# A change to a kernel

A Trainium2 kernel in Tile. Each change is traced through the code before it is run; then its result is given, and at the end why.

## The inputs

From the reference program:

~~~python
D_MODEL = 2048
BATCH = 1
SEQ = 256
DEPTH = 2
N_HEADS = 16
HEAD_DIM = 128
N_KV_HEADS = 4
Q_GROUP = N_HEADS // N_KV_HEADS
ATT_WIDTH = N_HEADS * HEAD_DIM
KV_WIDTH = N_KV_HEADS * HEAD_DIM
MOBA_BLOCK = 256
MOBA_TOPK = 3
Q_CHUNK = 128
SWA_WINDOW = 128
SWA_BLOCK = 128
NUM_BUCKETS = 32
MAX_DISTANCE = 128
D_FF = 5504
CONV_WIDTH = 3
N_A_LAYERS = DEPTH // 2
N_B_LAYERS = DEPTH - N_A_LAYERS
ALPHA = (2.0 * DEPTH) ** 0.25
BETA = (8.0 * DEPTH) ** -0.25
LN_EPS = 1e-5
NEG = -1e30
kernel_name = "yoco_moba_swa_convffn_deepnorm"
_drawn_inputs = setup_inputs
def setup_inputs(seed: int = 0) -> dict:
    key = jax.random.key(seed)
    ks = jax.random.split(key, 16)
    f32 = jnp.float32
    nrm = lambda k, shape, s: jax.random.normal(k, shape, f32) * s
    x = nrm(ks[0], (BATCH, SEQ, D_MODEL), 1.0)
    rel_bias = nrm(ks[1], (NUM_BUCKETS, N_HEADS), 0.5)
    qkv_scale = jnp.concatenate([jnp.ones((2 * ATT_WIDTH,), f32), jnp.full((ATT_WIDTH,), BETA, f32)])
    moba_w_qkv = nrm(ks[2], (N_A_LAYERS, D_MODEL, 3 * ATT_WIDTH), D_MODEL ** -0.5) * qkv_scale
    moba_w_o = nrm(ks[3], (N_A_LAYERS, ATT_WIDTH, D_MODEL), BETA * ATT_WIDTH ** -0.5)
    kv_scale = jnp.concatenate([jnp.ones((KV_WIDTH,), f32), jnp.full((KV_WIDTH,), BETA, f32)])
    swa_w_kv = nrm(ks[4], (D_MODEL, 2 * KV_WIDTH), D_MODEL ** -0.5) * kv_scale
    swa_w_q = nrm(ks[5], (N_B_LAYERS, D_MODEL, ATT_WIDTH), D_MODEL ** -0.5)
    swa_sinks = nrm(ks[6], (N_B_LAYERS, N_HEADS), 1.0)
    swa_w_o = nrm(ks[7], (N_B_LAYERS, ATT_WIDTH, D_MODEL), BETA * ATT_WIDTH ** -0.5)
    ffn_w_up = nrm(ks[8], (DEPTH, D_MODEL, 2 * D_FF), D_MODEL ** -0.5)
    ffn_conv_w = nrm(ks[9], (DEPTH, CONV_WIDTH, 2 * D_FF), CONV_WIDTH ** -0.5)
    ffn_conv_b = nrm(ks[10], (DEPTH, 2 * D_FF), 0.01)
    ffn_w_down = nrm(ks[11], (DEPTH, D_FF, D_MODEL), BETA * D_FF ** -0.5)
    ln_g = 1.0 + nrm(ks[12], (DEPTH, 2, D_MODEL), 0.02)
    ln_b = nrm(ks[13], (DEPTH, 2, D_MODEL), 0.02)
    return {"x": x, "rel_bias": rel_bias, "moba_w_qkv": moba_w_qkv, "moba_w_o": moba_w_o,
            "swa_w_kv": swa_w_kv, "swa_w_q": swa_w_q, "swa_sinks": swa_sinks, "swa_w_o": swa_w_o,
            "ffn_w_up": ffn_w_up, "ffn_conv_w": ffn_conv_w, "ffn_conv_b": ffn_conv_b,
            "ffn_w_down": ffn_w_down, "ln_g": ln_g, "ln_b": ln_b}
def setup_inputs(seed=0):
    import zlib
    import numpy as np
    out = dict(_drawn_inputs(seed))
    spreads = {}
    factors = {'swa_sinks': 25.728, 'ffn_conv_b': 8.0, 'rel_bias': 2.822, 'swa_w_q': 2.747}
    for name, (base, spread) in spreads.items():
        noise = np.random.default_rng([zlib.crc32(name.encode()), seed]).standard_normal(out[name].shape)
        drawn = base * np.exp(spread * noise) if base else spread * noise
        out[name] = __import__('jax').numpy.asarray(drawn.astype(out[name].dtype))
    for name, factor in factors.items():
        out[name] = (out[name] * factor).astype(out[name].dtype)
    return out
~~~

## The kernel

This version passes the check below.

~~~python
import math
from contextlib import ExitStack
import numpy as np
import concourse.bass as bass
import concourse.tile as tile
from concourse import mybir
from concourse.masks import make_identity
from concourse._compat import with_exitstack
F32 = mybir.dt.float32
F32R = mybir.dt.float32r
AF = mybir.ActivationFunctionType
ALU = mybir.AluOpType
AX = mybir.AxisListType
P = 128
T = 256
D = 2048
KB = D // P
NH = 16
KVH = 4
GRP = NH // KVH
DFF = 5504
FT = DFF // P
NCH = D // 512
NBUCKET = 32
MAXD = 128
WINDOW = 128
ALPHA = math.sqrt(2.0)
EPS = 1e-5
NEG = -1e30
SCALE = P ** -0.5
UL = 384
RAW_BUFS = 4
HALF_BUFS = 4
AHEAD = HALF_BUFS - 1
HW = 1024
@with_exitstack
def trunk(ctx: ExitStack, tc: tile.TileContext, wst, xT_in, x_in, relb, onehot, umask, sinks, conv, ln_g, ln_b, out):
    nc = tc.nc
    ctx.enter_context(tc.manual_schedule())
    const = ctx.enter_context(tc.tile_pool(name="const", bufs=1))
    wpool = ctx.enter_context(tc.tile_pool(name="wpool", bufs=RAW_BUFS))
    spool = ctx.enter_context(tc.tile_pool(name="spool", bufs=HALF_BUFS))
    psum = ctx.enter_context(tc.tile_pool(name="psum", bufs=4, space=bass.MemoryType.PSUM))
    dram = ctx.enter_context(tc.tile_pool(name="dram", bufs=1, space=bass.MemoryType.DRAM))
    stat = ctx.enter_context(tc.tile_pool(name="stat", bufs=4))
    gbp = ctx.enter_context(tc.tile_pool(name="gbp", bufs=1))
    n_halves = wst.shape[0]
    raws, halves = {}, {}
    todo = {"load": 0, "split": 0}
    def load_weights():
        u = todo["load"]
        if u < n_halves:
            raws[u] = wpool.tile([P, HW], F32, name="raw")
            nc.sync.dma_start(raws[u], wst[u])
            todo["load"] += 1
    def split_upto(i):
        while todo["split"] <= min(i, n_halves - 1):
            s = todo["split"]
            r = raws.pop(s)
            wh = spool.tile([P, HW], F32R, name="wh")
            wl = spool.tile([P, HW], F32R, name="wl")
            nc.scalar.activation(wh, r, AF.Copy)
            nc.vector.tensor_tensor(out=wl, in0=r, in1=wh.bitcast(F32), op=ALU.subtract)
            halves[s] = (wh, wl)
            todo["split"] += 1
            load_weights()
    slot = {"now": 0}
    agenda = {}
    def at(s, f, *a):
        agenda.setdefault(max(s, slot["now"]), []).append((f, a))
    def step():
        for f, a in agenda.pop(slot["now"], []):
            f(*a)
        slot["now"] += 1
    def flush():
        while agenda:
            step()
    nexth = {"i": 0}
    def take(ahead=AHEAD):
        i = nexth["i"]
        nexth["i"] += 1
        split_upto(i + ahead)
        return halves.pop(i)
    xT = const.tile([P, KB, 2 * T], F32R, name="xT")
    res = const.tile([P, 2, D], F32, name="res")
    with tc.tile_pool(name="x0", bufs=1) as x0p:
        xc = x0p.tile([P, KB, T], F32, name="xc")
        for k0, k1 in ((0, 2), (2, 4), (4, 8), (8, 12), (12, 16)):
            nc.sync.dma_start(xc[:, k0:k1], xT_in[:, k0:k1, :])
            if todo["load"] < RAW_BUFS:
                load_weights()
            nc.scalar.activation(xT[:, k0:k1, 0:T], xc[:, k0:k1], AF.Copy)
            nc.vector.tensor_tensor(out=xT[:, k0:k1, T:2 * T], in0=xc[:, k0:k1],
                                    in1=xT[:, k0:k1, 0:T].bitcast(F32), op=ALU.subtract)
            if k0 < 8:
                split_upto(todo["split"])
    def load_residual():
        for t in range(2):
            nc.gpsimd.dma_start(res[:, t, :], x_in[t * P:(t + 1) * P, :])
    at(24, load_residual)
    ident = const.tile([P, P], F32, name="ident")
    make_identity(nc, ident)
    eps = const.tile([P, 1], F32, name="eps")
    nc.vector.memset(eps, EPS)
    sk = const.tile([P, NH], F32, name="sk")
    nc.gpsimd.dma_start(sk, bass.AP(tensor=sinks.tensor, offset=sinks.offset, ap=[[0, P], [1, NH]]))
    nsk = const.tile([P, NH], F32, name="nsk")
    nc.vector.tensor_scalar(nsk, sk, -1.0, None, op0=ALU.mult)
    junk = const.tile([P, 1], F32, name="junk")
    ud = dram.tile([2, NH, UL], F32, name="ud")
    band = dram.tile([2, NH, P, 2 * P], F32, name="band")
    with tc.tile_pool(name="up", bufs=1) as up:
        rb = up.tile([NBUCKET, NH], F32, name="rb")
        nc.gpsimd.dma_start(rb, relb)
        oh = up.tile([NBUCKET, UL], F32, name="oh")
        nc.gpsimd.dma_start(oh, onehot)
        um = up.tile([NH, 2, UL], F32, name="um")
        nc.gpsimd.dma_start(um, umask)
        pu = psum.tile([P, 512], F32, name="at")
        nc.tensor.matmul(pu[:NH, :UL], rb, oh, start=True, stop=True)
        us = up.tile([NH, 2, UL], F32, name="us")
        for l in range(2):
            nc.vector.tensor_tensor(out=us[:, l], in0=pu[:NH, :UL], in1=um[:, l], op=ALU.add)
            nc.gpsimd.dma_start(ud[l], us[:, l])
    def spread_bias(l, h0, h1):
        a = ud[l, h0:h1, :]
        nc.gpsimd.dma_start(band[l, h0:h1], bass.AP(tensor=a.tensor, offset=a.offset + P - 1,
                                                    ap=[[UL, h1 - h0], [-1, P], [1, 2 * P]]))
    def load_bias(bias, l, h0, h1):
        nc.gpsimd.dma_start(bias[:, h0:h1, :], band[l, h0:h1].rearrange("h q j -> q h j"))
    def ws_unit(acc, ordered=True):
        def cols(w, j):
            return w[:, j * P:(j + 1) * P]
        o = acc[:, 0:T]
        if not ordered:
            pair = [take(AHEAD - i) for i in range(2)]
            for k in range(KB):
                wh, wl = pair[k // 8]
                nc.tensor.matmul(o, cols(wh, k % 8), xT[:, k, 0:T], start=(k == 0), stop=False)
                nc.tensor.matmul(o, cols(wl, k % 8), xT[:, k, 0:T], start=False, stop=False)
            for k in range(KB):
                nc.tensor.matmul(o, cols(pair[k // 8][0], k % 8), xT[:, k, T:2 * T], start=False, stop=(k == KB - 1))
            for i in range(2):
                step()
            return
        for hf in range(2):
            wh, wl = take()
            for j in range(8):
                k = hf * 8 + j
                nc.tensor.matmul(acc, cols(wh, j), xT[:, k, :], start=(k == 0), stop=False)
                nc.tensor.matmul(o, cols(wl, j), xT[:, k, 0:T], start=False, stop=(k == KB - 1))
            step()
    class Moving:
        def __init__(self, src, nk):
            self.src, self.nk, self.half, self.pos = src, nk, None, 0
        def block(self, ahead=AHEAD):
            if self.pos % 2 == 0:
                self.half = take(ahead)
            j = self.pos % 2
            self.pos += 1
            return [w[:, j * 512:(j + 1) * 512] for w in self.half]
        def mm(self, acc, k, t, wh, wl):
            sh = self.src[:, k, t * P:(t + 1) * P]
            sl = self.src[:, k, T + t * P:T + (t + 1) * P]
            nc.tensor.matmul(acc, sh, wh, start=(k == 0), stop=False)
            nc.tensor.matmul(acc, sh, wl, start=False, stop=False)
            nc.tensor.matmul(acc, sl, wh, start=False, stop=(k == self.nk - 1))
        def tilewise(self, accs, k, n, done):
            blocks = [self.block(AHEAD - i // 2) for i in range(n)]
            for t in range(2):
                for i, (wh, wl) in enumerate(blocks):
                    self.mm(accs[t], k + i, t, wh, wl)
                    if t and i % 2:
                        split_upto(nexth["i"] + i // 2)
                        step()
                done(t)
        def chunk(self, accs, early=None, late=None):
            k = 0
            if early:
                k = 2 * HALF_BUFS
                self.tilewise(accs, 0, k, early)
            last = min(2 * HALF_BUFS, self.nk) if late else 0
            if last:
                last -= (self.pos + self.nk - k - last) % 2
            while k < self.nk - last:
                wh, wl = self.block()
                for t in range(2):
                    self.mm(accs[t], k, t, wh, wl)
                k += 1
                if self.pos % 2 == 0:
                    step()
            if late:
                self.tilewise(accs, k, last, late)
    def acc_tile():
        return psum.tile([P, 512], F32, name="acc")
    def project_out(src, nk, li, after, preload):
        mv = Moving(src, nk)
        stats = stat.tile([P, 2, NCH, 6], F32, name="stats", bufs=1)
        gb = gbp.tile([P, 2, D], F32, name="gb")
        for i, a in enumerate((ln_g, ln_b)):
            nc.gpsimd.dma_start(gb[:, i], bass.AP(tensor=a.tensor, offset=a.offset + li * D, ap=[[0, P], [1, D]]))
        ag, rs = {}, {}
        def evac(n, t, acc):
            z = res[:, t, n * 512:(n + 1) * 512]
            nc.vector.scalar_tensor_tensor(z, z, ALPHA, acc, op0=ALU.mult, op1=ALU.add)
            nc.vector.bn_stats(stats[:, t, n, :], z)
        def moments(t):
            ag[t] = stat.tile([P, 2], F32, name="ag")
            nc.vector.bn_aggr(ag[t], stats[:, t, :, :])
            sd = stat.tile([P, 1], F32, name="sd")
            nc.scalar.activation(sd, ag[t][:, 1:2], AF.Sqrt, bias=eps, scale=1.0)
            if t:
                nc.scalar.activation(junk, eps, preload)
            rs[t] = stat.tile([P, 1], F32, name="rs")
            return sd
        def norm(t, c):
            cs = slice(c * 512, (c + 1) * 512)
            z = res[:, t, cs]
            nc.vector.scalar_tensor_tensor(z, z, ag[t][:, 0:1], gb[:, 0, cs], op0=ALU.subtract, op1=ALU.mult)
            nc.vector.scalar_tensor_tensor(z, z, rs[t], gb[:, 1, cs], op0=ALU.mult, op1=ALU.add)
            if not after:
                nc.sync.dma_start(out[t * P:(t + 1) * P, cs], z)
        def turn(t, c):
            pt = psum.tile([P, 512], F32, name="at")
            for j in range(4):
                k = 4 * c + j
                nc.tensor.transpose(pt[:, j * P:(j + 1) * P], res[:, t, k * P:(k + 1) * P], ident)
            nc.scalar.activation(xT[:, 4 * c:4 * c + 4, t * P:(t + 1) * P],
                                 pt.rearrange("p (a b) -> p a b", a=4), AF.Copy)
            return pt
        def low(t, c, pt):
            nc.vector.tensor_tensor(out=xT[:, 4 * c:4 * c + 4, T + t * P:T + (t + 1) * P],
                                    in0=pt.rearrange("p (a b) -> p a b", a=4),
                                    in1=xT[:, 4 * c:4 * c + 4, t * P:(t + 1) * P].bitcast(F32), op=ALU.subtract)
        def late(t):
            evac(NCH - 1, t, accs[t])
            if t == 0 or not after:
                sd = moments(t)
                nc.vector.reciprocal(rs[t], sd)
                for c in range(NCH):
                    norm(t, c)
                return
            pts = [turn(0, c) for c in range(2)]
            sd = moments(1)
            for c in range(2):
                low(0, c, pts[c])
            nc.vector.reciprocal(rs[1], sd)
            pts += [turn(0, c) for c in range(2, NCH)]
            norm(1, 0)
            low(0, 2, pts[2])
            norm(1, 1)
            low(0, 3, pts[3])
            norm(1, 2)
            norm(1, 3)
        for n in range(NCH):
            accs = [acc_tile(), acc_tile()]
            if n < NCH - 1:
                mv.chunk(accs)
                for t in range(2):
                    evac(n, t, accs[t])
            else:
                nc.scalar.activation(junk, eps, AF.Sqrt)
                mv.chunk(accs, late=late)
        def rest():
            pts = [turn(1, c) for c in range(NCH)]
            for c in range(NCH):
                low(1, c, pts[c])
        return rest
    def attention(pool, l, h, qk, vt, kT, bias, oT, s0):
        S = {}
        def scores():
            ps = psum.tile([P, 512], F32, name="at")
            nc.tensor.matmul(ps[:, 0:P], qk[:, 0:P], kT[:, 0:P], start=True, stop=True)
            nc.tensor.matmul(ps[:, P:3 * P], qk[:, P:2 * P], kT[:, 0:2 * P], start=True, stop=True)
            L = pool.tile([P, 3 * P], F32, name="L", bufs=3)
            nc.vector.scalar_tensor_tensor(L[:, 0:P], ps[:, 0:P], SCALE, bias[:, h, P:2 * P], op0=ALU.mult, op1=ALU.add)
            nc.vector.scalar_tensor_tensor(L[:, P:3 * P], ps[:, P:3 * P], SCALE, bias[:, h, :], op0=ALU.mult, op1=ALU.add)
            nm = stat.tile([P, 2], F32, name="nm")
            nc.vector.reduce_max(nm[:, 0:1], L[:, 0:P], axis=AX.X, negate=True)
            nc.vector.reduce_max(nm[:, 1:2], L[:, P:3 * P], axis=AX.X, negate=True)
            if l:
                nc.vector.tensor_scalar(nm, nm, nsk[:, h:h + 1], None, op0=ALU.min)
            sm = stat.tile([P, 2], F32, name="sm")
            nc.scalar.activation(L[:, 0:P], L[:, 0:P], AF.Exp, bias=nm[:, 0:1], scale=1.0, accum_out=sm[:, 0:1])
            nc.scalar.activation(L[:, P:3 * P], L[:, P:3 * P], AF.Exp, bias=nm[:, 1:2], scale=1.0, accum_out=sm[:, 1:2])
            if l:
                es = stat.tile([P, 2], F32, name="es")
                nc.scalar.activation(es, nm, AF.Exp, bias=sk[:, h:h + 1], scale=1.0)
                nc.vector.tensor_tensor(out=sm, in0=sm, in1=es, op=ALU.add)
            rs = stat.tile([P, 2], F32, name="rsm")
            nc.vector.reciprocal(rs, sm)
            nc.vector.tensor_scalar(L[:, 0:P], L[:, 0:P], rs[:, 0:1], None, op0=ALU.mult)
            nc.vector.tensor_scalar(L[:, P:3 * P], L[:, P:3 * P], rs[:, 1:2], None, op0=ALU.mult)
            S["L"] = L
        def transposes():
            pt = psum.tile([P, 512], F32, name="at")
            for j in range(3):
                nc.tensor.transpose(pt[:, j * P:(j + 1) * P], S["L"][:, j * P:(j + 1) * P], ident)
            PT = pool.tile([P, 3 * P], F32, name="PT", bufs=3)
            nc.scalar.activation(PT, pt[:, 0:3 * P], AF.Copy)
            S["PT"] = PT
        def values():
            po = psum.tile([P, 512], F32, name="at")
            PT = S["PT"]
            nc.tensor.matmul(po[:, 0:T], vt[:, 0, :], PT[:, 0:T], start=True, stop=False)
            nc.tensor.matmul(po[:, P:T], vt[:, 1, :], PT[:, T:T + P], start=False, stop=True)
            nc.scalar.activation(oT[:, h, 0:T], po[:, 0:T], AF.Copy)
            nc.vector.tensor_tensor(out=oT[:, h, T:2 * T], in0=po[:, 0:T], in1=oT[:, h, 0:T].bitcast(F32),
                                    op=ALU.subtract)
        at(s0 + 1, scores)
        at(s0 + 3, transposes)
        at(s0 + 4, values)
    def layer_attention(l, rest):
        with tc.tile_pool(name=f"att{l}", bufs=2) as pool:
            bias = pool.tile([P, NH, 2 * P], F32, name="bias", bufs=1)
            for i, h in enumerate(range(0, NH, 4)):
                at(slot["now"] + (8 - 4 * l) * i, spread_bias, l, h, h + 4)
                at(slot["now"] + (8 - 4 * l) * i, load_bias, bias, l, h, h + 4)
            oT = pool.tile([P, NH, 2 * T], F32R, name="oT", bufs=1)
            def v_group(early=None):
                mv = Moving(xT, KB)
                accs = [acc_tile(), acc_tile()]
                mv.chunk(accs, early=early)
                vt = pool.tile([P, 2, 512], F32, name="vt", bufs=1 if l else 2)
                for t in range(2):
                    nc.scalar.activation(vt[:, t, :], accs[t], AF.Copy)
                return vt
            def feat_unit(name, bufs):
                acc = acc_tile()
                ws_unit(acc)
                o = pool.tile([P, T], F32, name=name, bufs=bufs)
                nc.scalar.activation(o, acc[:, T:2 * T], AF.Copy)
                nc.vector.tensor_tensor(out=o, in0=acc[:, 0:T], in1=o, op=ALU.add)
                return o
            if l == 0:
                for g in range(NH // 4):
                    vt = v_group()
                    for j in range(4):
                        h = 4 * g + j
                        q = feat_unit("qT", 4)
                        k = feat_unit("kT", 4)
                        attention(pool, l, h, q, vt[:, :, j * P:(j + 1) * P], k, bias, oT, slot["now"])
            else:
                vt = v_group(lambda t: rest() if t == 0 else None)
                ks = [feat_unit("kT", KVH) for _ in range(KVH)]
                for h in range(NH):
                    q = feat_unit("qT", 4)
                    j = h // GRP
                    attention(pool, l, h, q, vt[:, :, j * P:(j + 1) * P], ks[j], bias, oT, slot["now"])
            return project_out(oT, NH, 2 * l, True, AF.Gelu_apprx_tanh)
    def layer_ffn(l, rest):
        with tc.tile_pool(name=f"ffn{l}", bufs=2) as pool:
            aT = pool.tile([P, FT, 2 * T], F32R, name="aT", bufs=1)
            cw = pool.tile([P, FT, 2, 4], F32, name="cw", bufs=1)
            nc.gpsimd.dma_start(cw, conv[l])
            rest()
            for i in range(FT):
                a = []
                for s in range(2):
                    first = i == 0 and s == 0
                    acc = acc_tile()
                    ws_unit(acc, not first)
                    w = cw[:, i, s, :]
                    h = acc[:, 0:T]
                    if not first:
                        h = pool.tile([P, T], F32, name="h")
                        nc.scalar.activation(h, acc[:, T:2 * T], AF.Copy)
                        nc.vector.tensor_tensor(out=h, in0=acc[:, 0:T], in1=h, op=ALU.add)
                    c = pool.tile([P, T], F32, name=f"c{s}")
                    nc.scalar.activation(c, h, AF.Identity, bias=w[:, 3:4], scale=w[:, 2:3])
                    nc.vector.scalar_tensor_tensor(c[:, 1:T], h[:, 0:T - 1], w[:, 1:2], c[:, 1:T], op0=ALU.mult, op1=ALU.add)
                    nc.vector.scalar_tensor_tensor(c[:, 2:T], h[:, 0:T - 2], w[:, 0:1], c[:, 2:T], op0=ALU.mult, op1=ALU.add)
                    if s == 0:
                        nc.scalar.activation(c, c, AF.Gelu_apprx_tanh)
                    a.append(c)
                nc.vector.tensor_tensor(out=a[0], in0=a[0], in1=a[1], op=ALU.mult)
                nc.scalar.activation(aT[:, i, 0:T], a[0], AF.Copy)
                nc.vector.tensor_tensor(out=aT[:, i, T:2 * T], in0=a[0], in1=aT[:, i, 0:T].bitcast(F32), op=ALU.subtract)
            return project_out(aT, FT, 2 * l + 1, l == 0, AF.Exp)
    rest = None
    for l in range(2):
        rest = layer_ffn(l, layer_attention(l, rest))
    flush()
def _bucket(d):
    n = np.maximum(d, 0)
    me = NBUCKET // 2
    nf = np.maximum(n, 1).astype(np.float32)
    large = me + (np.log(nf / np.float32(me)) / np.float32(math.log(MAXD / me)) * np.float32(NBUCKET - me)).astype(np.int32)
    return np.where(n < me, n, np.minimum(large, NBUCKET - 1))
def _consts():
    d = 2 * P - 1 - np.arange(UL)
    onehot = (_bucket(d)[None, :] == np.arange(NBUCKET)[:, None]).astype(np.float32)
    m0 = np.where(d >= 0, 0.0, NEG).astype(np.float32)
    m1 = np.where((d >= 0) & (d < WINDOW), 0.0, NEG).astype(np.float32)
    return onehot, np.broadcast_to(np.stack([m0, m1]), (NH, 2, UL)).copy()
def _still(w):
    k, n = w.shape
    return w.reshape(2, k // P // 2, P, n // P, P).transpose(3, 0, 2, 1, 4).reshape(n // P, 2, P, HW)
def _moving(w):
    k, n = w.shape
    b = w.reshape(k // P, P, n // 512, 512).transpose(2, 0, 1, 3).reshape(-1, 2, P, 512)
    return b.transpose(0, 2, 1, 3).reshape(-1, P, HW)
def _stream(w_qkv, w_o0, w_kv, w_q, w_o1, w_up, w_down):
    parts = []
    q, k, v = (w_qkv[:, i * D:(i + 1) * D] for i in range(3))
    for g in range(4):
        c = slice(512 * g, 512 * (g + 1))
        parts.append(_moving(v[:, c]))
        parts.append(np.stack([_still(q[:, c]), _still(k[:, c])], 1).reshape(-1, P, HW))
    def ffn(l):
        up = w_up[l]
        parts.append(np.stack([_still(up[:, :DFF]), _still(up[:, DFF:])], 1).reshape(-1, P, HW))
        parts.append(_moving(w_down[l]))
    parts.append(_moving(w_o0))
    ffn(0)
    parts.append(_moving(w_kv[:, 512:]))
    parts.append(_still(w_kv[:, :512]).reshape(-1, P, HW))
    parts.append(_still(w_q).reshape(-1, P, HW))
    parts.append(_moving(w_o1))
    ffn(1)
    return np.concatenate(parts, 0)
def kernel(**inputs):
    import concourse.bacc as _bacc
    from concourse.bass_utils import run_bass_kernel_spmd as _run
    a = {k: np.asarray(v) for k, v in inputs.items()}
    x = a["x"].reshape(T, D)
    onehot, umask = _consts()
    cv = np.concatenate([a["ffn_conv_w"], a["ffn_conv_b"][:, None, :]], 1)
    cv = cv.reshape(2, 4, 2, FT, P).transpose(0, 4, 3, 2, 1)
    host = {
        "wst": _stream(a["moba_w_qkv"][0], a["moba_w_o"][0], a["swa_w_kv"], a["swa_w_q"][0], a["swa_w_o"][0],
                       a["ffn_w_up"], a["ffn_w_down"]),
        "xT": x.reshape(T, KB, P).transpose(2, 1, 0),
        "x": x,
        "rel_bias": a["rel_bias"],
        "onehot": onehot,
        "umask": umask,
        "sinks": a["swa_sinks"],
        "conv": cv,
        "ln_g": a["ln_g"].reshape(4, D),
        "ln_b": a["ln_b"].reshape(4, D),
    }
    nc = _bacc.Bacc("TRN2", target_bir_lowering=False, num_devices=1)
    arrays, ap = {}, {}
    for name, v in host.items():
        v = np.ascontiguousarray(v)
        arrays[f"in_{name}_dram"] = v
        ap[name] = nc.dram_tensor(f"in_{name}_dram", v.shape, mybir.dt.from_np(v.dtype), kind="ExternalInput").ap()
    o = nc.dram_tensor("out_0_dram", (T, D), F32, kind="ExternalOutput").ap()
    with tile.TileContext(nc) as tc:
        trunk(tc, ap["wst"], ap["xT"], ap["x"], ap["rel_bias"], ap["onehot"], ap["umask"], ap["sinks"], ap["conv"],
              ap["ln_g"], ap["ln_b"], o)
    r = _run(nc, [arrays], core_ids=[0])
    return r.results[0]["out_0_dram"].reshape(1, T, D)
~~~

## The check

Each version is built for the chip and then run in the instruction-level simulator with its race detector on. The run must end, and the outputs must be finite and agree with the reference within bounds. A version can fail by a data race, a semaphore race, a deadlock, NaN or inf, wrong values, a read of memory that it has not written, or a refusal by the build. The simulator fills memory that was never written with NaN and refuses most reads of bytes that still belong to an earlier tile. Tile gives a tile its slot at its first write; tiles of one tag take their slots in the order in which the code first writes them, while other ready work may be reordered; a deadlock over slots is found when the kernel is built.

## Change 1, to the kernel above

~~~diff
--- before.py
+++ after.py
@@ -34,7 +34,7 @@
 AHEAD = HALF_BUFS - 1
 HW = 1024
 @with_exitstack
-def trunk(ctx: ExitStack, tc: tile.TileContext, wst, xT_in, x_in, relb, onehot, umask, sinks, conv, ln_g, ln_b, out):
+def trunk(ctx: ExitStack, tc: tile.TileContext, wst, xT_in, x_in, relb, onehot, umask, sinks, conv_in, ln_g, ln_b, out):
     nc = tc.nc
     ctx.enter_context(tc.manual_schedule())
     const = ctx.enter_context(tc.tile_pool(name="const", bufs=1))
@@ -65,21 +65,24 @@
             todo["split"] += 1
             load_weights()
     slot = {"now": 0}
-    agenda = {}
-    def at(s, f, *a):
-        agenda.setdefault(max(s, slot["now"]), []).append((f, a))
+    before, behind = {}, {}
+    def at(n, f, *a):
+        before.setdefault(slot["now"] + n, []).append((f, a))
+    def pe_at(n, f, *a):
+        behind.setdefault(slot["now"] + n, []).append((f, a))
+    def run(agenda):
+        for n in sorted(n for n in agenda if n <= slot["now"]):
+            for f, a in agenda.pop(n):
+                f(*a)
     def step():
-        for f, a in agenda.pop(slot["now"], []):
-            f(*a)
+        run(behind)
         slot["now"] += 1
-    def flush():
-        while agenda:
-            step()
     nexth = {"i": 0}
     def take(ahead=AHEAD):
         i = nexth["i"]
         nexth["i"] += 1
         split_upto(i + ahead)
+        run(before)
         return halves.pop(i)
     xT = const.tile([P, KB, 2 * T], F32R, name="xT")
     res = const.tile([P, 2, D], F32, name="res")
@@ -140,8 +143,11 @@
                 nc.tensor.matmul(o, cols(wl, k % 8), xT[:, k, 0:T], start=False, stop=False)
             for k in range(KB):
                 nc.tensor.matmul(o, cols(pair[k // 8][0], k % 8), xT[:, k, T:2 * T], start=False, stop=(k == KB - 1))
-            for i in range(2):
-                step()
+            step()
+            split_upto(nexth["i"])
+            run(before)
+            step()
+            split_upto(nexth["i"] + 1)
             return
         for hf in range(2):
             wh, wl = take()
@@ -171,8 +177,9 @@
                 for i, (wh, wl) in enumerate(blocks):
                     self.mm(accs[t], k + i, t, wh, wl)
                     if t and i % 2:
+                        step()
                         split_upto(nexth["i"] + i // 2)
-                        step()
+                        run(before)
                 done(t)
         def chunk(self, accs, early=None, late=None):
             k = 0
@@ -257,7 +264,7 @@
             if n < NCH - 1:
                 mv.chunk(accs)
                 for t in range(2):
-                    evac(n, t, accs[t])
+                    at(0, evac, n, t, accs[t])
             else:
                 nc.scalar.activation(junk, eps, AF.Sqrt)
                 mv.chunk(accs, late=late)
@@ -266,71 +273,83 @@
             for c in range(NCH):
                 low(1, c, pts[c])
         return rest
-    def attention(pool, l, h, qk, vt, kT, bias, oT, s0):
+    def attention(pool, l, h, qT, vt, kT, bias, oT):
+        at_tile = lambda: psum.tile([P, 512], F32, name="at")
+        L = pool.tile([P, 3 * P], F32, name="L", bufs=3)
+        PT = pool.tile([P, 3 * P], F32, name="PT", bufs=3)
+        nm = stat.tile([P, 2], F32, name="nm")
         S = {}
+        tiles = ((0, slice(0, P)), (1, slice(P, 3 * P)))
         def scores():
-            ps = psum.tile([P, 512], F32, name="at")
-            nc.tensor.matmul(ps[:, 0:P], qk[:, 0:P], kT[:, 0:P], start=True, stop=True)
-            nc.tensor.matmul(ps[:, P:3 * P], qk[:, P:2 * P], kT[:, 0:2 * P], start=True, stop=True)
-            L = pool.tile([P, 3 * P], F32, name="L", bufs=3)
-            nc.vector.scalar_tensor_tensor(L[:, 0:P], ps[:, 0:P], SCALE, bias[:, h, P:2 * P], op0=ALU.mult, op1=ALU.add)
-            nc.vector.scalar_tensor_tensor(L[:, P:3 * P], ps[:, P:3 * P], SCALE, bias[:, h, :], op0=ALU.mult, op1=ALU.add)
-            nm = stat.tile([P, 2], F32, name="nm")
-            nc.vector.reduce_max(nm[:, 0:1], L[:, 0:P], axis=AX.X, negate=True)
-            nc.vector.reduce_max(nm[:, 1:2], L[:, P:3 * P], axis=AX.X, negate=True)
+            S["ps"] = ps = at_tile()
+            nc.tensor.matmul(ps[:, 0:P], qT[:, 0:P], kT[:, 0:P], start=True, stop=True)
+            nc.tensor.matmul(ps[:, P:3 * P], qT[:, P:T], kT[:, 0:T], start=True, stop=True)
+        def logits():
+            for t, c in tiles:
+                nc.vector.scalar_tensor_tensor(L[:, c], S["ps"][:, c], SCALE, bias[:, h, (1 - t) * P:2 * P],
+                                               op0=ALU.mult, op1=ALU.add)
+                nc.vector.reduce_max(nm[:, t:t + 1], L[:, c], axis=AX.X, negate=True)
             if l:
                 nc.vector.tensor_scalar(nm, nm, nsk[:, h:h + 1], None, op0=ALU.min)
+        def softmax():
             sm = stat.tile([P, 2], F32, name="sm")
-            nc.scalar.activation(L[:, 0:P], L[:, 0:P], AF.Exp, bias=nm[:, 0:1], scale=1.0, accum_out=sm[:, 0:1])
-            nc.scalar.activation(L[:, P:3 * P], L[:, P:3 * P], AF.Exp, bias=nm[:, 1:2], scale=1.0, accum_out=sm[:, 1:2])
+            for t, c in tiles:
+                nc.scalar.activation(L[:, c], L[:, c], AF.Exp, bias=nm[:, t:t + 1], scale=1.0, accum_out=sm[:, t:t + 1])
             if l:
                 es = stat.tile([P, 2], F32, name="es")
                 nc.scalar.activation(es, nm, AF.Exp, bias=sk[:, h:h + 1], scale=1.0)
                 nc.vector.tensor_tensor(out=sm, in0=sm, in1=es, op=ALU.add)
             rs = stat.tile([P, 2], F32, name="rsm")
             nc.vector.reciprocal(rs, sm)
-            nc.vector.tensor_scalar(L[:, 0:P], L[:, 0:P], rs[:, 0:1], None, op0=ALU.mult)
-            nc.vector.tensor_scalar(L[:, P:3 * P], L[:, P:3 * P], rs[:, 1:2], None, op0=ALU.mult)
-            S["L"] = L
+            for t, c in tiles:
+                nc.vector.tensor_scalar(L[:, c], L[:, c], rs[:, t:t + 1], None, op0=ALU.mult)
         def transposes():
-            pt = psum.tile([P, 512], F32, name="at")
+            S["pt"] = pt = at_tile()
             for j in range(3):
-                nc.tensor.transpose(pt[:, j * P:(j + 1) * P], S["L"][:, j * P:(j + 1) * P], ident)
-            PT = pool.tile([P, 3 * P], F32, name="PT", bufs=3)
-            nc.scalar.activation(PT, pt[:, 0:3 * P], AF.Copy)
-            S["PT"] = PT
+                nc.tensor.transpose(pt[:, j * P:(j + 1) * P], L[:, j * P:(j + 1) * P], ident)
+        def probabilities():
+            nc.scalar.activation(PT, S["pt"][:, 0:3 * P], AF.Copy)
         def values():
-            po = psum.tile([P, 512], F32, name="at")
-            PT = S["PT"]
+            S["po"] = po = at_tile()
             nc.tensor.matmul(po[:, 0:T], vt[:, 0, :], PT[:, 0:T], start=True, stop=False)
             nc.tensor.matmul(po[:, P:T], vt[:, 1, :], PT[:, T:T + P], start=False, stop=True)
+        def outputs():
+            po = S["po"]
             nc.scalar.activation(oT[:, h, 0:T], po[:, 0:T], AF.Copy)
             nc.vector.tensor_tensor(out=oT[:, h, T:2 * T], in0=po[:, 0:T], in1=oT[:, h, 0:T].bitcast(F32),
                                     op=ALU.subtract)
-        at(s0 + 1, scores)
-        at(s0 + 3, transposes)
-        at(s0 + 4, values)
+        pe_at(0, scores)
+        at(1, logits)
+        at(2, softmax)
+        pe_at(2, transposes)
+        at(3, probabilities)
+        pe_at(3, values)
+        at(4, outputs)
     def layer_attention(l, rest):
         with tc.tile_pool(name=f"att{l}", bufs=2) as pool:
             bias = pool.tile([P, NH, 2 * P], F32, name="bias", bufs=1)
             for i, h in enumerate(range(0, NH, 4)):
-                at(slot["now"] + (8 - 4 * l) * i, spread_bias, l, h, h + 4)
-                at(slot["now"] + (8 - 4 * l) * i, load_bias, bias, l, h, h + 4)
+                at((8 - 4 * l) * i, spread_bias, l, h, h + 4)
+                at((8 - 4 * l) * i, load_bias, bias, l, h, h + 4)
             oT = pool.tile([P, NH, 2 * T], F32R, name="oT", bufs=1)
             def v_group(early=None):
                 mv = Moving(xT, KB)
                 accs = [acc_tile(), acc_tile()]
                 mv.chunk(accs, early=early)
                 vt = pool.tile([P, 2, 512], F32, name="vt", bufs=1 if l else 2)
-                for t in range(2):
-                    nc.scalar.activation(vt[:, t, :], accs[t], AF.Copy)
+                def evac():
+                    for t in range(2):
+                        nc.scalar.activation(vt[:, t, :], accs[t], AF.Copy)
+                at(0, evac)
                 return vt
             def feat_unit(name, bufs):
                 acc = acc_tile()
                 ws_unit(acc)
                 o = pool.tile([P, T], F32, name=name, bufs=bufs)
-                nc.scalar.activation(o, acc[:, T:2 * T], AF.Copy)
-                nc.vector.tensor_tensor(out=o, in0=acc[:, 0:T], in1=o, op=ALU.add)
+                def evac():
+                    nc.scalar.activation(o, acc[:, T:2 * T], AF.Copy)
+                    nc.vector.tensor_tensor(out=o, in0=acc[:, 0:T], in1=o, op=ALU.add)
+                at(0, evac)
                 return o
             if l == 0:
                 for g in range(NH // 4):
@@ -339,48 +358,51 @@
                         h = 4 * g + j
                         q = feat_unit("qT", 4)
                         k = feat_unit("kT", 4)
-                        attention(pool, l, h, q, vt[:, :, j * P:(j + 1) * P], k, bias, oT, slot["now"])
+                        attention(pool, l, h, q, vt[:, :, j * P:(j + 1) * P], k, bias, oT)
             else:
                 vt = v_group(lambda t: rest() if t == 0 else None)
                 ks = [feat_unit("kT", KVH) for _ in range(KVH)]
                 for h in range(NH):
                     q = feat_unit("qT", 4)
                     j = h // GRP
-                    attention(pool, l, h, q, vt[:, :, j * P:(j + 1) * P], ks[j], bias, oT, slot["now"])
+                    attention(pool, l, h, q, vt[:, :, j * P:(j + 1) * P], ks[j], bias, oT)
             return project_out(oT, NH, 2 * l, True, AF.Gelu_apprx_tanh)
     def layer_ffn(l, rest):
         with tc.tile_pool(name=f"ffn{l}", bufs=2) as pool:
             aT = pool.tile([P, FT, 2 * T], F32R, name="aT", bufs=1)
             cw = pool.tile([P, FT, 2, 4], F32, name="cw", bufs=1)
-            nc.gpsimd.dma_start(cw, conv[l])
+            nc.gpsimd.dma_start(cw, conv_in[l])
             rest()
+            def conv(i, s, acc, whole, c):
+                w = cw[:, i, s, :]
+                h = acc[:, 0:T]
+                if not whole:
+                    h = pool.tile([P, T], F32, name="h")
+                    nc.scalar.activation(h, acc[:, T:2 * T], AF.Copy)
+                    nc.vector.tensor_tensor(out=h, in0=acc[:, 0:T], in1=h, op=ALU.add)
+                nc.vector.tensor_scalar(c, h, w[:, 2:3], w[:, 3:4], op0=ALU.mult, op1=ALU.add)
+                nc.vector.scalar_tensor_tensor(c[:, 1:T], h[:, 0:T - 1], w[:, 1:2], c[:, 1:T], op0=ALU.mult, op1=ALU.add)
+                nc.vector.scalar_tensor_tensor(c[:, 2:T], h[:, 0:T - 2], w[:, 0:1], c[:, 2:T], op0=ALU.mult, op1=ALU.add)
+            def gate(i, g, v):
+                nc.vector.tensor_tensor(out=g, in0=g, in1=v, op=ALU.mult)
+            def store(i, g):
+                nc.scalar.activation(aT[:, i, 0:T], g, AF.Copy)
+                nc.vector.tensor_tensor(out=aT[:, i, T:2 * T], in0=g, in1=aT[:, i, 0:T].bitcast(F32), op=ALU.subtract)
             for i in range(FT):
-                a = []
-                for s in range(2):
+                g, v = (pool.tile([P, T], F32, name=f"c{s}") for s in range(2))
+                for s, c in enumerate((g, v)):
                     first = i == 0 and s == 0
                     acc = acc_tile()
                     ws_unit(acc, not first)
-                    w = cw[:, i, s, :]
-                    h = acc[:, 0:T]
-                    if not first:
-                        h = pool.tile([P, T], F32, name="h")
-                        nc.scalar.activation(h, acc[:, T:2 * T], AF.Copy)
-                        nc.vector.tensor_tensor(out=h, in0=acc[:, 0:T], in1=h, op=ALU.add)
-                    c = pool.tile([P, T], F32, name=f"c{s}")
-                    nc.scalar.activation(c, h, AF.Identity, bias=w[:, 3:4], scale=w[:, 2:3])
-                    nc.vector.scalar_tensor_tensor(c[:, 1:T], h[:, 0:T - 1], w[:, 1:2], c[:, 1:T], op0=ALU.mult, op1=ALU.add)
-                    nc.vector.scalar_tensor_tensor(c[:, 2:T], h[:, 0:T - 2], w[:, 0:1], c[:, 2:T], op0=ALU.mult, op1=ALU.add)
+                    at(0, conv, i, s, acc, first, c)
                     if s == 0:
-                        nc.scalar.activation(c, c, AF.Gelu_apprx_tanh)
-                    a.append(c)
-                nc.vector.tensor_tensor(out=a[0], in0=a[0], in1=a[1], op=ALU.mult)
-                nc.scalar.activation(aT[:, i, 0:T], a[0], AF.Copy)
-                nc.vector.tensor_tensor(out=aT[:, i, T:2 * T], in0=a[0], in1=aT[:, i, 0:T].bitcast(F32), op=ALU.subtract)
+                        at(1, nc.scalar.activation, c, c, AF.Gelu_apprx_tanh)
+                at(0, gate, i, g, v)
+                at(1, store, i, g)
             return project_out(aT, FT, 2 * l + 1, l == 0, AF.Exp)
     rest = None
     for l in range(2):
         rest = layer_ffn(l, layer_attention(l, rest))
-    flush()
 def _bucket(d):
     n = np.maximum(d, 0)
     me = NBUCKET // 2
~~~

### Trace

1. Hunks in order.
 - The `conv` argument becomes `conv_in`.
 - `agenda` splits into `before` and `behind`. Offsets become relative, `take` runs `before`, `step` runs `behind`, and `flush` goes.
 - The unordered `ws_unit` gets a step, split, run, step, split tail.
 - `tilewise` steps before it splits, then runs `before`.
 - `project_out` defers `evac` for n<3.
 - `attention` splits into seven pieces; tags `at`, `L`, `PT`, `nm`, `sm`, `es`, `rsm` keep their shapes.
 - The bias loads use relative slots, and the `vt`, `qT`, `kT` evacuations are deferred.
 - The FFN defers `conv`, `gate`, `store` and the Gelu; the first conv tap moves from ScalarE to `tensor_scalar`.
 - The final `flush()` is removed.

2. The hazard class. Deferred Python calls change emission order. A read emitted before its write reads unwritten bytes, or what the bytes held before. A new tile's first write emitted ahead of the old tile's last access in that slot can deadlock. Each tag must be checked for both.

3. Scheduler. `run` takes every key `<= slot["now"]` in sorted order, so a skipped slot is picked up later, never lost. None of the called functions adds to the dict being walked. `take` splits first, then runs `before`, then its matmuls are emitted. `step` runs `behind` and only then increments.

4. First head of layer 0. The q unit ends and registers its evac; the k unit's first `take` emits it. The k unit ends at slot s: `before[s]` holds k's evac, `behind[s]` scores.
 - The next `take` emits k's evac and the following `step` emits scores, so both operands are written before `nc.tensor.matmul(ps[:, 0:P], qT[:, 0:P], ...)`.
 - At s+1 `take` gives logits. At s+2 `take` gives softmax and `step` transposes. At s+3, probabilities then values. At s+4, outputs.
 - Every piece follows its producer: L before softmax before transposes, PT before values.

5. Head 3 of a group is followed by `v_group`, not a feature unit. `block()` at pos 0 calls `take` (k's evac), and pos 2 triggers `step` (scores). Eight steps cover s to s+7, so values at s+3 read the old `vt` before the new one is written at the next unit's `take`. With two `vt` buffers the order also holds for slots.

6. Does layer 1, at one head per two slots, overfill `at` (4 banks)? At an even slot, `behind` emits transposes of h-1 (registered earlier), then scores of h: two live. The next `take` emits logits of h and probabilities of h-1, ending both reads. The next `step` opens `po` of h-1, read by outputs one `take` later. At most three are live, below four. L opens at s+1 and closes at s+2; `nm` the same; PT opens and closes around s+3. Three buffers of L and PT and four of `nm` are enough.

7. Does `project_out` read `oT` too early? Head 15 registers at s. Chunk 0 takes at k=0,2,4,6,8, which are slots s to s+4, so `outputs` is emitted at k=8. `oT[:, 15]` is first read at k=15. Head 14 in layer 1 lands at s+2, that is k=4. Both precede their readers.

8. `acc`, four banks. A unit's acc is evacuated at the next unit's first `take`, before its matmuls. In `project_out` with nk=16, the evac of chunk n precedes chunk n+1's first matmul. With FT=43, chunk 1 starts at pos 43, which is odd, so block 0 has no `take`. The evac of chunk 0 comes at block 1, while four acc tiles are live. Chunk 2's tiles come after that. Four banks hold it.

9. Last chunk, nk=43: pos 129, `last` = 8 since (129+43-8)%2 = 0. Its k=1 block takes, so `evac(2, ...)` for both tiles is emitted long before `late(0)` runs `bn_aggr`. Chunk 3 evacuates directly. All four stats entries are thus written.

10. `tilewise`. Four takes use ahead 3,2,1,0, splitting to i0+3. In t=1 after i=1, `split_upto(nexth["i"] + 0)` reaches i0+4, reusing the slot of half i0, whose last matmul was just emitted. Moving `step` ahead of that split leaves it so. In the unordered unit nexth is i+2, and the first `take` split to i+3, so both new split calls find nothing to do.

11. FFN unit, s=0 ending at slot b: conv at b, Gelu at b+1, both emitted during the s=1 unit. s=1 ends at b+2, where the list order is conv, gate; store comes at b+3. The next i's conv for `c0` is at b+4, after store. Two buffers each suffice. i=42's store comes at chunk 0's second `take` (k=2), before `aT[:, 42]` is read at k=42. `conv` with `whole` true reads only `acc[:, 0:T]`, the columns the unordered unit wrote.

12. New operand: `nc.vector.tensor_scalar(c, h, w[:, 2:3], w[:, 3:4], op0=ALU.mult, op1=ALU.add)`. It has one tensor input, from PSUM or SBUF, and two fp32 pointer scalars of one dtype. The Trainium skill's VectorE page allows two [P, 1] scalars that share a dtype, and its PSUM page bars only a second tensor input from PSUM. The value equals scale times h plus bias as before. In the next lines only `h` can be in PSUM; `c` is SBUF.

13. Logits slices: t=0 uses `bias[:, h, P:2P]`, 128 wide; t=1 uses `0:2P`, 256 wide, matching `slice(P, 3 * P)`. These are the old operands.

14. Bias and residual. Layer 0 loads group i at slot 8i, and its heads start after 24i+8; layer 1 loads at 4i while v and k units take 16 slots. `load_residual` at 24 precedes the first `evac`, after 96 slots.

15. Without `flush`, is anything left? The last registrations are `evac(2, ...)` in layer 1's FFN, run at chunk 3's next `take`. Attention pieces drain in chunk 0 of their own `project_out`, inside the pool's `with`. Nothing outlives its pool.

16. `rest` and `late` open four `at` tiles, each after earlier attention tiles are read; the `low` calls of `late` precede `rest`. Closures bind per call (`accs`, `S`, `o`), and project_out passes `accs[t]` by value.

17. Weighing. No read precedes its write and no slot is reclaimed before its last access is emitted. The riskiest access is the delayed `evac` across an odd FT chunk, closed by `psum` with `bufs=4` and the `take` at the second block. The forecast is a pass.

Verdict before the run: it passes the check (chance of passing: 93 in 100).

### Result

The version passed the check.

## Why change 1 passed

A near version read memory that it had not written, or went out of bounds:

~~~text
RuntimeError: Attempt to read data for sbuf tensor stats_8076 (id: 1227) accessed memory that's potentially conflicting with
  - stats_2703 (line 204, id: 433)
~~~

From that version to this one:

~~~diff
--- before.py
+++ after.py
@@ -72,6 +72,7 @@
         behind.setdefault(slot["now"] + n, []).append((f, a))
     def run(agenda):
-        for f, a in agenda.pop(slot["now"], []):
-            f(*a)
+        for n in sorted(n for n in agenda if n <= slot["now"]):
+            for f, a in agenda.pop(n):
+                f(*a)
     def step():
         run(behind)
~~~

The weakest place is the deferred `at(0, evac, n, t, accs[t])` in `project_out` when `nk` is `FT` = 43. Chunk 0 covers positions 0 to 42. Its last block takes a half but does not step, so both evacs are filed under the current slot s.

Chunk 1 begins at the odd position 43. That block calls no `take`, brings `pos` to 44 and calls `step()`, so the slot becomes s+1 before the next `run(before)`. Chunk 3 begins at the odd position 129, so the evacs of chunk 2 meet the same gap.

The deciding rule comes from the code: `for n in sorted(n for n in agenda if n <= slot["now"])` also runs overdue keys. The near version's `agenda.pop(slot["now"], [])` looked up s+1 only, so by the code those evacs were never emitted, and neither was their `bn_stats(stats[:, t, n, :], z)`.

Its message fits: a read of `stats_8076` met bytes still belonging to `stats_2703`. `stats` has `bufs=1`, so a new tile reuses the old slot. The reader is likely `nc.vector.bn_aggr(ag[t], stats[:, t, :, :])`, in the first FFN's `project_out` after attention's; the message does not name the instruction. With 16 blocks per chunk the attention projections never start a chunk on an odd position.

The trace in hindsight. The forecast was right. Steps 3 and 8 decided it: "a skipped slot is picked up later, never lost", and position 43 is odd, so the evac waits for block 1. Step 9 carried this to position 129 and to all four stats entries before `bn_aggr`. Step 17 credits `bufs=4` and the second block's `take`; those keep the banks free, but the `<=` test of step 3 is what makes that `take` emit the evacs. The pass settles slot order when the kernel is built and read-after-write order in the simulator; a chip was not run.

To carry over. When work is deferred to numbered slots, check every place where the slot counter can advance without the queue being run, such as an odd chunk length, and whether the lookup still finds overdue entries.
